# Background adaLN column jobs: when each weight tile is reduced after its load, and how finished v banks are evacuated

A Trainium2 kernel in Tile, reviewed for correctness before it was run.

## The reference

~~~python
import math
import jax, jax.numpy as jnp
from jax import lax
import numpy as np
D_MODEL = 2048
BATCH = 1
SEQ = 256
DEPTH = 1
SSM_WIDTH = D_MODEL // 2
SSM_GROUP = 16
SSM_GROUPS = SSM_WIDTH // SSM_GROUP
SSM_STATE = 64
DT_MIN = 0.001
DT_MAX = 0.1
ATTN_HEADS = 8
HEAD_DIM = 128
ATTN_WIDTH = ATTN_HEADS * HEAD_DIM
MOBA_BLOCK = 256
MOBA_TOPK = 3
Q_BLOCK = 128
REL_BUCKETS = 32
REL_MAX_DIST = 128
D_FF = 4 * D_MODEL
N_MOD = 6
EPS = 1e-6
NEG_INF = -1e30
IN_WIDTH = SSM_WIDTH + 3 * ATTN_WIDTH + 2 * D_MODEL
kernel_name = "hybrid_s5_moba_gated_block"
def rms_norm(x, g):
    x32 = x.astype(jnp.float32)
    y = x32 * lax.rsqrt(jnp.mean(x32 * x32, axis=-1, keepdims=True) + EPS)
    return (y * g.astype(jnp.float32)).astype(x.dtype)
def _ssm_combine(lhs, rhs):
    a_re1, a_im1, b_re1, b_im1 = lhs
    a_re2, a_im2, b_re2, b_im2 = rhs
    a_re = a_re2 * a_re1 - a_im2 * a_im1
    a_im = a_re2 * a_im1 + a_im2 * a_re1
    b_re = a_re2 * b_re1 - a_im2 * b_im1 + b_re2
    b_im = a_re2 * b_im1 + a_im2 * b_re1 + b_im2
    return (a_re, a_im, b_re, b_im)
def s5_branch(u, a_re, a_im, log_dt, b_re, b_im, c_re, c_im, d_skip, w_glu, b_glu):
    bsz, seq_len, _ = u.shape
    f32 = jnp.float32
    u32 = u.astype(f32).reshape(bsz, seq_len, SSM_GROUPS, SSM_GROUP)
    a_re = a_re.astype(f32)
    a_im = a_im.astype(f32)
    dt = jnp.exp(log_dt.astype(f32))[:, None]
    mag = jnp.exp(dt * a_re)
    abar_re = mag * jnp.cos(dt * a_im)
    abar_im = mag * jnp.sin(dt * a_im)
    den = a_re * a_re + a_im * a_im
    p_re = abar_re - 1.0
    f_re = (p_re * a_re + abar_im * a_im) / den
    f_im = (abar_im * a_re - p_re * a_im) / den
    b_re = b_re.astype(f32)
    b_im = b_im.astype(f32)
    bbar_re = f_re[..., None] * b_re - f_im[..., None] * b_im
    bbar_im = f_re[..., None] * b_im + f_im[..., None] * b_re
    bu_re = jnp.einsum('blgp,gnp->blgn', u32, bbar_re)
    bu_im = jnp.einsum('blgp,gnp->blgn', u32, bbar_im)
    a_seq_re = jnp.broadcast_to(abar_re, bu_re.shape)
    a_seq_im = jnp.broadcast_to(abar_im, bu_im.shape)
    _, _, s_re, s_im = lax.associative_scan(
        _ssm_combine, (a_seq_re, a_seq_im, bu_re, bu_im), axis=1)
    y = (jnp.einsum('blgn,gpn->blgp', s_re, c_re.astype(f32))
         - jnp.einsum('blgn,gpn->blgp', s_im, c_im.astype(f32)))
    y = y.reshape(bsz, seq_len, SSM_WIDTH) + d_skip.astype(f32) * u32.reshape(bsz, seq_len, SSM_WIDTH)
    y = jax.nn.gelu(y).astype(u.dtype)
    return y * jax.nn.sigmoid(y @ w_glu + b_glu)
def t5_bucket(rel):
    n = jnp.maximum(rel, 0)
    max_exact = REL_BUCKETS // 2
    nf = jnp.maximum(n, 1).astype(jnp.float32)
    large = max_exact + (jnp.log(nf / max_exact) / math.log(REL_MAX_DIST / max_exact)
                         * (REL_BUCKETS - max_exact)).astype(jnp.int32)
    large = jnp.minimum(large, REL_BUCKETS - 1)
    return jnp.where(n < max_exact, n, large)
def moba_attention(q, k, v, rel_bias):
    bsz, seq_len = q.shape[0], q.shape[1]
    n_blk = -(-seq_len // MOBA_BLOCK)
    pad = n_blk * MOBA_BLOCK - seq_len
    n_sel = min(MOBA_TOPK, n_blk - 1)
    q = q.transpose(0, 2, 1, 3)
    k = jnp.pad(k.transpose(0, 2, 1, 3), ((0, 0), (0, 0), (0, pad), (0, 0)))
    v = jnp.pad(v.transpose(0, 2, 1, 3), ((0, 0), (0, 0), (0, pad), (0, 0)))
    kb = k.reshape(bsz, ATTN_HEADS, n_blk, MOBA_BLOCK, HEAD_DIM)
    vb = v.reshape(bsz, ATTN_HEADS, n_blk, MOBA_BLOCK, HEAD_DIM)
    kmean = jnp.mean(kb.astype(jnp.float32), axis=3).astype(k.dtype)
    bias_table = rel_bias.T
    head_ix = jnp.arange(ATTN_HEADS)
    n_qblk = seq_len // Q_BLOCK
    scale = HEAD_DIM ** -0.5
    blk_off = jnp.arange(MOBA_BLOCK)
    def one_block(i):
        b = i // n_qblk
        q0 = (i % n_qblk) * Q_BLOCK
        own = q0 // MOBA_BLOCK
        qc = lax.dynamic_slice_in_dim(lax.dynamic_index_in_dim(q, b, 0, keepdims=False),
                                      q0, Q_BLOCK, axis=1)
        kb_b = lax.dynamic_index_in_dim(kb, b, 0, keepdims=False)
        vb_b = lax.dynamic_index_in_dim(vb, b, 0, keepdims=False)
        q_pos = q0 + jnp.arange(Q_BLOCK)
        k_own = lax.dynamic_index_in_dim(kb_b, own, 1, keepdims=False)
        v_own = lax.dynamic_index_in_dim(vb_b, own, 1, keepdims=False)
        rel_own = q_pos[:, None] - (own * MOBA_BLOCK + blk_off)[None, :]
        s_own = (jnp.einsum('hqd,hsd->hqs', qc, k_own).astype(jnp.float32) * scale
                 + bias_table[:, t5_bucket(rel_own)].astype(jnp.float32))
        s_own = jnp.where(rel_own[None] >= 0, s_own, NEG_INF)
        if n_sel == 0:
            p = jax.nn.softmax(s_own, axis=-1).astype(v.dtype)
            return jnp.einsum('hqs,hsd->hqd', p, v_own)
        gate = jnp.einsum('hqd,hnd->hqn', qc, kmean[b]).astype(jnp.float32)
        gate = jnp.where(jnp.arange(n_blk) < own, gate, NEG_INF)
        _, sel = lax.top_k(gate, n_sel)
        valid = jnp.arange(n_sel) < own
        kg = kb_b[head_ix[:, None, None], sel]
        vg = vb_b[head_ix[:, None, None], sel]
        rel_sel = q_pos[None, :, None, None] - (sel[..., None] * MOBA_BLOCK + blk_off)
        s_sel = (jnp.einsum('hqd,hqksd->hqks', qc, kg).astype(jnp.float32) * scale
                 + bias_table[head_ix[:, None, None, None], t5_bucket(rel_sel)].astype(jnp.float32))
        s_sel = jnp.where(valid[None, None, :, None], s_sel, NEG_INF)
        s = jnp.concatenate([s_sel.reshape(ATTN_HEADS, Q_BLOCK, n_sel * MOBA_BLOCK), s_own], axis=-1)
        p = jax.nn.softmax(s, axis=-1).astype(v.dtype)
        p_sel = p[..., :n_sel * MOBA_BLOCK].reshape(ATTN_HEADS, Q_BLOCK, n_sel, MOBA_BLOCK)
        return (jnp.einsum('hqks,hqksd->hqd', p_sel, vg)
                + jnp.einsum('hqs,hsd->hqd', p[..., n_sel * MOBA_BLOCK:], v_own))
    o = lax.map(one_block, jnp.arange(bsz * n_qblk))
    o = o.reshape(bsz, n_qblk, ATTN_HEADS, Q_BLOCK, HEAD_DIM).transpose(0, 1, 3, 2, 4)
    return o.reshape(bsz, seq_len, ATTN_WIDTH)
def setup_inputs(seed: int = 0) -> dict:
    key = jax.random.key(seed)
    ks = jax.random.split(key, 24)
    f32 = jnp.float32
    nrm = lambda k, shape, s: jax.random.normal(k, shape, f32) * s
    n_idx = jnp.arange(SSM_STATE, dtype=f32)
    a_re = -0.5 + nrm(ks[4], (DEPTH, SSM_GROUPS, SSM_STATE), 0.01)
    a_im = math.pi * n_idx + nrm(ks[5], (DEPTH, SSM_GROUPS, SSM_STATE), 0.01)
    log_dt = jax.random.uniform(ks[6], (DEPTH, SSM_GROUPS), f32,
                                math.log(DT_MIN), math.log(DT_MAX))
    return {
        "x": nrm(ks[0], (BATCH, SEQ, D_MODEL), 1.0),
        "c": nrm(ks[1], (BATCH, D_MODEL), 1.0),
        "rel_bias": nrm(ks[2], (REL_BUCKETS, ATTN_HEADS), 0.5),
        "w_ada": nrm(ks[3], (DEPTH, D_MODEL, N_MOD * D_MODEL), 0.5 * D_MODEL ** -0.5),
        "b_ada": nrm(ks[7], (DEPTH, N_MOD * D_MODEL), 0.02),
        "norm_mix_g": 1.0 + nrm(ks[8], (DEPTH, D_MODEL), 0.02),
        "w_in": nrm(ks[9], (DEPTH, D_MODEL, IN_WIDTH), D_MODEL ** -0.5),
        "ssm_a_re": a_re,
        "ssm_a_im": a_im,
        "ssm_log_dt": log_dt,
        "ssm_b_re": nrm(ks[10], (DEPTH, SSM_GROUPS, SSM_STATE, SSM_GROUP), (2 * SSM_GROUP) ** -0.5),
        "ssm_b_im": nrm(ks[11], (DEPTH, SSM_GROUPS, SSM_STATE, SSM_GROUP), (2 * SSM_GROUP) ** -0.5),
        "ssm_c_re": nrm(ks[12], (DEPTH, SSM_GROUPS, SSM_GROUP, SSM_STATE), (2 * SSM_STATE) ** -0.5),
        "ssm_c_im": nrm(ks[13], (DEPTH, SSM_GROUPS, SSM_GROUP, SSM_STATE), (2 * SSM_STATE) ** -0.5),
        "ssm_d": nrm(ks[14], (DEPTH, SSM_WIDTH), 1.0),
        "w_glu": nrm(ks[15], (DEPTH, SSM_WIDTH, SSM_WIDTH), SSM_WIDTH ** -0.5),
        "b_glu": nrm(ks[16], (DEPTH, SSM_WIDTH), 0.02),
        "w_proj_ssm": nrm(ks[17], (DEPTH, SSM_WIDTH, D_MODEL), SSM_WIDTH ** -0.5),
        "w_proj_attn": nrm(ks[18], (DEPTH, ATTN_WIDTH, D_MODEL), ATTN_WIDTH ** -0.5),
        "w_out": nrm(ks[19], (DEPTH, D_MODEL, D_MODEL), D_MODEL ** -0.5),
        "norm_mlp_g": 1.0 + nrm(ks[20], (DEPTH, D_MODEL), 0.02),
        "w_ff1": nrm(ks[21], (DEPTH, D_MODEL, D_FF), D_MODEL ** -0.5),
        "w_ff2": nrm(ks[22], (DEPTH, D_FF, D_MODEL), D_FF ** -0.5),
        "norm_final_g": 1.0 + nrm(ks[23], (D_MODEL,), 0.02),
    }
def reference(x, c, rel_bias, w_ada, b_ada, norm_mix_g, w_in, ssm_a_re, ssm_a_im, ssm_log_dt,
              ssm_b_re, ssm_b_im, ssm_c_re, ssm_c_im, ssm_d, w_glu, b_glu, w_proj_ssm,
              w_proj_attn, w_out, norm_mlp_g, w_ff1, w_ff2, norm_final_g):
    bsz, seq_len, _ = x.shape
    split_at = [SSM_WIDTH, SSM_WIDTH + ATTN_WIDTH, SSM_WIDTH + 2 * ATTN_WIDTH,
                SSM_WIDTH + 3 * ATTN_WIDTH, SSM_WIDTH + 3 * ATTN_WIDTH + D_MODEL]
    c_act = jax.nn.silu(c)
    for l in range(DEPTH):
        mod = c_act @ w_ada[l] + b_ada[l]
        sh1, sc1, g1, sh2, sc2, g2 = [m[:, None, :] for m in jnp.split(mod, N_MOD, axis=-1)]
        h = rms_norm(x, norm_mix_g[l]) * (1.0 + sc1) + sh1
        proj = h @ w_in[l]
        u, q, k, v, ga, gb = jnp.split(proj, split_at, axis=-1)
        y_ssm = s5_branch(u, ssm_a_re[l], ssm_a_im[l], ssm_log_dt[l], ssm_b_re[l], ssm_b_im[l],
                          ssm_c_re[l], ssm_c_im[l], ssm_d[l], w_glu[l], b_glu[l])
        shp = (bsz, seq_len, ATTN_HEADS, HEAD_DIM)
        y_att = moba_attention(q.reshape(shp), k.reshape(shp), v.reshape(shp), rel_bias)
        merged = (jax.nn.sigmoid(ga) * (y_ssm @ w_proj_ssm[l])
                  + jax.nn.sigmoid(gb) * (y_att @ w_proj_attn[l]))
        x = x + g1 * (merged @ w_out[l])
        h2 = rms_norm(x, norm_mlp_g[l]) * (1.0 + sc2) + sh2
        x = x + g2 * (jnp.square(jax.nn.relu(h2 @ w_ff1[l])) @ w_ff2[l])
    return rms_norm(x, norm_final_g)
_drawn_inputs = setup_inputs
def setup_inputs(seed=0):
    import zlib
    import numpy as np
    out = dict(_drawn_inputs(seed))
    spreads = {}
    factors = {'rel_bias': 3.412,
     'norm_mix_g': 8.0,
     'ssm_a_re': 64.0,
     'ssm_a_im': 64.0,
     'ssm_log_dt': 64.0,
     'ssm_b_re': 64.0,
     'ssm_b_im': 64.0,
     'ssm_c_re': 64.0,
     'ssm_c_im': 64.0,
     'w_glu': 2.732,
     'b_glu': 64.0,
     'norm_mlp_g': 6.184,
     'norm_final_g': 8.323}
    for name, (base, spread) in spreads.items():
        noise = np.random.default_rng([zlib.crc32(name.encode()), seed]).standard_normal(out[name].shape)
        drawn = base * np.exp(spread * noise) if base else spread * noise
        out[name] = __import__('jax').numpy.asarray(drawn.astype(out[name].dtype))
    for name, factor in factors.items():
        out[name] = (out[name] * factor).astype(out[name].dtype)
    return out
~~~

## The kernel before

This version passed the check below.

Parts that the change does not touch are left out, as marked.

~~~python
import math
from itertools import chain as chain_
from contextlib import ExitStack, nullcontext
import numpy as np
import concourse.bacc as bacc
import concourse.bass as bass
import concourse.tile as tile
from concourse import mybir
from concourse.bass_utils import run_bass_kernel_spmd as _run
from concourse.masks import make_identity
F32 = mybir.dt.float32
F32R = mybir.dt.float32r
I32 = mybir.dt.int32
AF = mybir.ActivationFunctionType
OP = mybir.AluOpType
AX = mybir.AxisListType
P = 128
S = 256
D = 2048
KT = D // P
DFF = 8192
H = 8
EPS = 1e-6
NEG = -1e30
MAGIC = 12582912.0
# ... lines 26 to 33 left out
GELU_A = math.sqrt(0.044715)
GELU_B = math.sqrt(2.0 / math.pi)
VL = 383
OFF = 300
HOT = 4000
# ... lines 39 to 41 left out
SC = 0.0
NS = 2
SL = 3
# ... lines 45 to 49 left out
RSA = 1.0
RS1 = .12
RS2 = .6
SEGS = ((2, 0, 2), (3, 0, 4), (4, 0, 4), (0, 2, 6), (1, 2, 6), (2, 2, 8), (3, 4, 8), (4, 4, 10), (0, 6, 10),
        (1, 6, 12), (2, 8, 12), (3, 8, 14), (4, 10, 16), (3, 14, 16), (0, 10, 16), (1, 12, 16), (2, 12, 16))
XP = ((0, 4), (4, 8), (8, 12), (12, 14), (14, 16))
RAT = 1.5
RSS = .43
RPA = .55
RWO = .62
RM = .55
NP = 4
NB = 10
VTT = 126
TW = 9
def _bucket_onehot():
    d = np.arange(256)
    nf = np.maximum(d, 1).astype(np.float32)
    large = 16 + (np.log(nf / np.float32(16)) / np.float32(math.log(8.0)) * np.float32(16)).astype(np.int32)
    b = np.where(d < 16, d, np.minimum(large, 31))
    oh = np.zeros((32, VL), np.float32)
    oh[b, 255 - d] = 1.0
    return oh
class Kern:
    def __init__(self, ctx, tc, a, out):
        self.tc, self.nc, self.a, self.out = tc, tc.nc, a, out
        e = ctx.enter_context
        self.cp = e(tc.tile_pool(name="cp", bufs=1))
        self.big = e(tc.tile_pool(name="big", bufs=1))
        self.wp = e(tc.tile_pool(name="wp", bufs=3))
        self.ps = e(tc.tile_pool(name="ps", bufs=1, space=bass.MemoryType.PSUM))
        self.dr = e(tc.tile_pool(name="dr", bufs=1, space=bass.MemoryType.DRAM))
        self.lanes = {}
        self.early = True
        self.sown = self.seed = None
        self.pool8 = None
        self.last = self.gate = self.hgate = self.agate = None
        self.gates = []
        self.done = []
        self.ring = [None] * 7
        self.tiles = 0
    def hot(self):
        return self.tc.high_priority(offset=HOT)
    def bank(self, name):
        return self.ps.tile([P, 512], F32, name=name, tag="mm", bufs=5)
    def four(self, name):
        if self.pool8 is None:
            return [self.bank(f"{name}{b}") for b in range(4)]
        self.pool8 = not self.pool8
        n = 1 if self.pool8 else 4
        return [(self.bank if b >= 4 - n else self.aux)(f"{name}{b}") for b in range(4)]
    def aux(self, name):
        return self.ps.tile([P, 512], F32, name=name, tag="ax", bufs=3)
    def tmp(self, name):
        return self.bank(name) if self.early else self.aux(name)
    def slot(self, tag, shape, dt=F32, name=None):
        return self.big.tile(shape, dt, name=name or tag, tag=tag, bufs=1)
    def a2(self, name):
        self.ahl = self.slot("AHL", [P, KT, 2, S], F32R, name=name)
        self.ah, self.al = self.ahl[:, :, 0, :], self.ahl[:, :, 1, :]
    def after(self, ins=None):
        return self.tc.issue_after(ins.ins) if ins else nullcontext()
    def pin(self, ins):
        return self.tc.keep_in_program_order(ins)
    def lane(self, name, jobs, rate, credit=0.0):
        self.lanes[name] = [list(jobs), rate, credit]
    def step(self):
        for ln in list(self.lanes.values()):
            ln[2] = min(ln[2] + ln[1], 3.0)
            while ln[0] and ln[2] >= 1.0:
                ln[2] -= 1.0
                ln[0].pop(0)()
    def flush(self, *names):
        for n in names or list(self.lanes):
            while self.lanes[n][0]:
                self.lanes[n][0].pop(0)()
    def raw(self):
        while True:
            e = self.ring.pop(0)
            if e is None:
                self.ring.append(e)
                return self.wp.tile([P, 1024], F32, name="wraw", tag="wraw", bufs=7)
            if self.tiles < e[1]:
                self.ring.append(e)
                return e[0]
    def lend(self, home, until):
        self.ring.append((home, until))
    def lend_x(self, kt, until):
        self.lend(self.x[:, kt:kt + 4, :].rearrange("p k s -> p (k s)"), until)
    def load(self, src, kt, c0):
        w = self.raw()
        self.tiles += 1
        with self.after(self.last if self.early else None):
            self.last = self.fetch = self.nc.sync.dma_start(w, src[kt * P:(kt + 1) * P, c0:c0 + 1024])
        return w
    def split(self, hi, lo, src):
        with self.after(self.hgate):
            h = self.nc.scalar.copy(hi, src)
        with self.after(self.gate):
            s = self.nc.vector.tensor_sub(lo, src, hi.bitcast(F32))
        self.done.append((s, h))
        return s
    def stream(self, src, kts, c0, homes=None):
        if kts is None:
            tiles = c0
        else:
            tiles = [(kt, c0) for kt in kts] if isinstance(c0, int) else [(kt, c) for kt in kts for c in c0]
        for n, (kt, c) in enumerate(tiles):
            with self.tc.high_priority(offset=OFF):
                w = self.load(src, kt, c)
                if homes and n in homes:
                    hi, lo = homes[n]()
                else:
                    hi = self.wp.tile([P, 1024], F32R, name="whi", tag="whi", bufs=4)
                    lo = self.wp.tile([P, 1024], F32R, name="wlo", tag="wlo", bufs=4)
                self.gate, self.hgate = self.gates.pop(0) if self.gates else (None, None)
                self.split(hi, lo, w)
                self.gate = self.hgate = None
# ... lines 168 to 178 left out
    def tile_t(self, banks, hi, lo, xh, xl, first, last, turn=None, blks=range(8)):
        nc = self.nc
        for blk in blks:
# ... lines 182 to 186 left out
            self.mm = nc.tensor.matmul(o, lo[:, c], xh, start=False, stop=last, skip_group_check=True)
    def gemm_t(self, src, kts, c0, xh, xl, koff=0, mid=None, seeds=None, pre=None, units=None):
        banks = self.seeded("pt", seeds)
        n = len(kts)
        for i, (kt, hi, lo) in enumerate(units or self.stream(src, kts, c0)):
            turn = pre(kt) if pre else None
            if mid and i == n // 2:
# ... lines 194 to 196 left out
    def gemm_2(self, src, kts, c0s, xh, xl, pre):
        banks = [[self.bank(f"pt{b}") for b in range(4)], [self.aux(f"pu{b}") for b in range(3)]]
        for i, (kt, hi, lo) in enumerate(self.stream(src, kts, c0s)):
# ... lines 200 to 203 left out
            if i == 1:
                pre((mm, self.mm))
                banks[1].append(self.bank("pu3"))
                self.tile_t(banks[1], hi, lo, x, y, True, last, blks=range(6, 8), turn=self.mm)
        return banks
    def stream2(self, src, kts, c0):
        for k0 in kts[::2]:
            with self.tc.high_priority(offset=OFF):
                w = self.wp.tile([P, 1024], F32, name="wraw", tag="wraw", bufs=7)
# ... lines 213 to 215 left out
                hi = self.wp.tile([P, 1024], F32R, name="whi", tag="whi", bufs=4)
                lo = self.wp.tile([P, 1024], F32R, name="wlo", tag="wlo", bufs=4)
                self.gate, self.hgate = self.gates.pop(0) if self.gates else (None, None)
                self.split(hi, lo, w)
                self.gate = self.hgate = None
# ... lines 221 to 248 left out
    def gemm_h(self, src, kts, c0, xh, xl, homes, tail, side=3, turns=((), ())):
# ... lines 250 to 260 left out
        for i, unit in enumerate(self.stream(src, kts, c0, homes)):
            if i == n - tail - 2:
                self.lanes["ada"][1] = 0.0
            for t in range(2):
                if t and i >= n - tail:
                    held.append((i,) + unit)
                    continue
                for s in range(2):
# ... lines 269 to 278 left out
    def gemm_e(self, src, kts, c0, xh, xl, homes, koff):
# ... lines 280 to 289 left out
        for i, unit in enumerate(self.stream(src, kts, c0, homes)):
            held.append((i,) + unit)
            for o, c in first:
                dot(o, 0, c, *held[-1])
# ... lines 294 to 296 left out
        for name, c in (("pe2", slice(0, 512)), ("pe3", slice(512, 768)), ("pe4", slice(768, 1024))):
            o = (self.aux(name) if name == "pe3" else self.bank(name))[:, 0:c.stop - c.start]
            for u in held:
                dot(o, 1, c, *u, last=last)
            then.append((o, c))
        yield then
    def tile_n(self, banks, hi, lo, kt, first, last, turn=None):
# ... lines 304 to 313 left out
    def gemm_n(self, src, kts, c0, xh, xl, koff=0, tail=1, seeds=None, pre=None, mid=None):
# ... lines 315 to 318 left out
        for i, unit in enumerate(self.stream(src, kts, c0)):
            u = (i,) + unit
            held.append(u)
            turn = pre(unit[0]) if pre else None
            if mid and i == n // 2:
# ... lines 324 to 351 left out
    def ada_one(self, kt, bank, dones, turns, behind=None):
# ... lines 353 to 355 left out
        for j in (1, 0):
            for i in range(2):
                w = own.pop(0) if own else self.wp.tile([P, 1024], F32, name="wraw", tag="wraw", bufs=7)
                with self.after(self.last):
                    self.last = nc.sync.dma_start(w, self.a["wa0"][kt, j, i])
                ws.append(w.rearrange("p (k n) -> p k n", k=8))
        for j in (1, 0):
            p = bank[:, P * j:P * (j + 1)]
# ... lines 364 to 377 left out
    def ada_two(self, dones):
# ... lines 379 to 382 left out
        def load(j, i):
            w = st[j, i] = own.pop(0)
            with self.after(self.last):
                self.last = nc.sync.dma_start(w, self.a["wa1"][j, i])
        def total(j, i):
            w = st.pop((j, i)).rearrange("p (k n) -> p k n", k=4)
            if i == 0 and j == 1:
                st["p"] = self.bank("adap")
# ... lines 391 to 406 left out
                    self.adap = nc.tensor.matmul(pc[:, k:k + 1], acc[:, k * P:(k + 1) * P], self.ones[:, 0:1],
                                                 start=True, stop=True, skip_group_check=True)
            dones[1 - j](pc)
            return self.adap
        return [(j, i) for j in (1, 0) for i in range(4)], load, total, finish
    def ada_job(self, vec, k0, n, done):
        nc, v = self.nc, self.nc.vector
        pc = self.cp.tile([P, 2 * n], F32, name="pc", tag=f"pc{n}", bufs=3)
        st = {}
        def load(i):
            w = st[i] = self.raw()
            r0 = vec * D + (k0 + i // 2) * P
            with self.after(self.last):
                ld = nc.sync.dma_start(w, self.a["wat"][r0:r0 + P, (i % 2) * 1024:(i % 2 + 1) * 1024])
            if self.early:
                self.last = ld
        def total(i):
            w = st.pop(i)
            with self.after(self.agate or self.done[-1][0]):
                v.scalar_tensor_tensor(w, w, 1.0, self.cb[:, (i % 2) * 1024:(i % 2 + 1) * 1024], op0=OP.mult,
                                       op1=OP.mult, accum_out=pc[:, i:i + 1])
            if i == 2 * n - 1:
                s = self.cp.tile([P, n], F32, name="pcs", tag=f"pcs{n}", bufs=2)
                v.tensor_add(s, pc[:, 0::2], pc[:, 1::2])
                done(s)
        return [(lambda i=i: load(i), lambda i=i: total(i)) for i in range(2 * n)]
    def ahead(self, units):
        def job(i):
            if i < len(units):
                units[i][0]()
            if i:
                units[i - 1][1]()
        return [lambda i=i: job(i) for i in range(len(units) + 1)]
    def cb_part(self, i, gate=None):
        p = self.aux("adab")
        for k in range(4):
            self.nc.tensor.transpose(p[:, k * P:(k + 1) * P], self.rc[:, 4 * i + k:4 * i + k + 1].to_broadcast([P, P]),
                                     self.ident)
        with self.after(gate):
            self.nc.scalar.copy(self.cb[:, 512 * i:512 * i + 512], p)
    def ada_bcast(self, cols, dst, gate=None):
        p = self.aux("adab")
        for i in range(4):
            with self.after(gate):
                self.nc.tensor.transpose(p[:, i * P:(i + 1) * P], cols[:, i:i + 1].to_broadcast([P, P]), self.ident)
        self.nc.scalar.copy(dst, p)
    def col(self, name, n):
        return self.cp.tile([P, n], F32, name=name, tag=name)
    def consts(self):
        nc, a = self.nc, self.a
        self.mpos = self.col("mpos", 1)
        nc.gpsimd.memset(self.mpos, MAGIC)
        self.half = self.col("half", 1)
        nc.gpsimd.memset(self.half, 0.5)
        self.mneg = self.col("mneg", 1)
        nc.gpsimd.memset(self.mneg, -MAGIC)
        self.hpi = self.col("hpi", 1)
        nc.gpsimd.memset(self.hpi, math.pi / 2)
        v = nc.vector
        self.rmask = self.col("rmask", 4)
        v.reduce_sum(self.rmask, self.ident.rearrange("p (h s c) -> p s h c", h=2, c=16), axis=AX.XY)
        self.id2 = self.col("id2", 64)
        v.tensor_add(self.id2, self.ident[:, 0:64], self.ident[:, 64:128])
        self.cvec = self.col("cvec", 64)
        nc.gpsimd.iota(self.cvec, pattern=[[1, 64]], base=-32, channel_multiplier=0,
                       allow_small_or_imprecise_dtypes=True)
    def rows(self):
# ... lines 474 to 486 left out
    def rstd(self, ss, n, name, base=None):
        nc = self.nc
        v = self.cp.tile([P, n], F32, name=name + "v", tag=name + "v")
        s = self.cp.tile([P, n], F32, name=name + "s", tag=name + "s")
        t = self.cp.tile([P, n], F32, name=name + "t", tag=name + "t")
# ... lines 492 to 535 left out
    def make_h0(self, kt, A, B):
        nc, v = self.nc, self.nc.vector
        h = self.big.tile([P, 2, S], F32, name="htmp", tag="htmp", bufs=1)
# ... lines 539 to 541 left out
        self.h0 = (v.tensor_sub(self.al[:, kt, :], h[:, 0], self.ah[:, kt, :].bitcast(F32)), hh)
        self.done.append(self.h0)
    def make_h1(self, kts, A, B):
        nc, v = self.nc, self.nc.vector
        for ks in self.pairs(kts):
            o = slice(ks[0], ks[-1] + 1)
            h = self.big.tile([P, 2, S], F32, name="htmp", tag="htmp", bufs=1)
# ... lines 549 to 554 left out
    def bias_prep(self):
# ... lines 556 to 558 left out
        rb = self.cp.tile([32, H], F32, name="rb", tag="rb")
# ... lines 560 to 566 left out
        self.scr = self.dr.tile([P, VL], F32, name="scr")
# ... lines 568 to 627 left out
    def ssm_sines(self, after):
# ... lines 629 to 637 left out
        AB = self.col("AB", 128)
        A = AB.rearrange("p (c k j) -> p c k j", c=2, k=2)
# ... lines 640 to 702 left out
    def parts(self, build, part):
        ops = []
        def job(i):
            if i == 0:
                ops.extend(build(part))
            with self.after(self.done[-1][0]):
                for op in ops[2 * i:2 * i + 2]:
                    op()
        return [lambda i=i: job(i) for i in range(3)]
    def ssm_build1(self, part):
        c = self.cmp
# ... lines 714 to 718 left out
        if part == 0:
            return self.cmul(c[:, 2], c[:, 3], self.fr, self.fi, c[:, 0], c[:, 1])
        elif part < 3:
            x = (c[:, 2], c[:, 3]) if part == 1 else (bp[:, 0, :, 3], bp[:, 1, :, 3])
            return self.cmul(bp[:, 0, :, 4 - part], bp[:, 1, :, 4 - part], *A1, *x)
# ... lines 724 to 772 left out
    def ssm_builds(self):
        return ([lambda: None] * 2
                + sum([self.parts(self.ssm_build1, i) for i in (0, 1)], [])
                + sum([self.parts(self.ssm_build3, i) for i in (0, 1)], []) + self.ssm_build4() + [self.bias_load]
                + sum([self.parts(self.ssm_build1, i) for i in (2, 3)], [])
                + [lambda i=i, b=b: self.ssm_build2(i, b) for i in range(2) for b in range(4)])
    def pairs(self, kts):
# ... lines 780 to 792 left out
    def make_h(self, kts, A, B):
        nc = self.nc
        for ks in self.pairs(kts):
            h = self.big.tile([P, 2, S], F32, name="htmp", tag="htmp", bufs=1)
# ... lines 797 to 801 left out
    def attn1(self, h):
# ... lines 803 to 809 left out
        st = self.cp.tile([P, 6], F32, name="ast", tag="ast", bufs=2)
# ... lines 811 to 834 left out
    def attn_jobs(self):
        def job(*fs):
            def run():
                for f, h in fs:
                    f(h)
            return run
        jobs = [job((self.attn1, 0)), job((self.attn1, 1))]
        for h in range(H):
            jobs.append(job((self.attn2, h)))
            jobs.append(job((self.attn3, h), (self.attn1, h + 2)) if h + 2 < H else job((self.attn3, h)))
        return jobs
    def hop(self, out, q):
# ... lines 847 to 944 left out
    def ssm_gelu(self):
        nc, v = self.nc, self.nc.vector
        for h in range(4):
            y = self.U2[:, h, :]
            t = self.big.tile([P, 512], F32, name="gt", tag="htmp", bufs=1)
# ... lines 950 to 955 left out
    def body(self):
# ... lines 957 to 990 left out
        def mod1(k0, n):
            return (self.ada_job(1, k0, n, fin_scale(1, A1, lambda: self.gmix, k0, n))
                    + self.ada_job(0, k0, n, fin_shift(0, B1, k0, n)))
        def mod2(ch):
            return (self.ada_job(4, 4 * ch, 4, fin_scale(4, A2, lambda: self.gmlp, 4 * ch, 4))
                    + self.ada_job(3, 4 * ch, 4, lambda acc: (fin_shift(3, B2, 4 * ch, 4)(acc), mods.add(ch))))
        mods = set()
        win = a["w_in"][0]
# ... lines 999 to 1024 left out
        def second(i):
            with self.tc.high_priority(offset=OF1):
# ... lines 1027 to 1033 left out
                if i == 1:
                    for w in self.vt:
                        self.lend(w, 34)
                    self.lane("ada", self.ahead(chain) + late, R0, -.3)
                    turns["a"] = self.scopy
                if i == 3:
# ... lines 1040 to 1052 left out
        def u_home():
            if self.uT is None:
                self.uT = self.slot("S3", [P, 4, 8, 64], name="uT")
            return [(self.uT[:, :, 2 * b:2 * b + 2, :], lambda p: p.rearrange("p (k c s) -> p s k c", k=2, s=4))
                    for b in range(4)]
        def g_home(part):
            if part and "p" not in gpart:
                gpart["p"] = self.slot("S4", [P, 2, 1024], name="gp")
            if not part:
                self.ga = self.slot("X16", [P, 2, 2, 1024], name="ga")
            t = gpart["p"] if part else self.ga[:, 0]
            return [(t[:, b // 2, (b % 2) * 512:(b % 2 + 1) * 512], lambda p: p) for b in range(4)]
        gpart = {}
        def evac(homes, banks, after=None):
            for (d, view), bank in zip(homes, banks):
                with self.hot(), self.after(after):
                    after = nc.scalar.copy(d, view(bank))
            return after
        held = []
        def late_evac(after):
            if held:
                return evac(*held.pop(), after=after)
        g1t = {}
        def gcol(vec, ch, acc):
            s = self.cp.tile([P, 4], F32, name="gc", tag=f"gc{ch}", bufs=1)
            v.tensor_add(s, acc, self.bada[vec][:, 4 * ch:4 * ch + 4])
            return s
        def fin_g1(ch):
            def f(acc):
                g1t[ch] = gcol(2, ch, acc)
            return f
        def g1_row(ch):
            while ch not in g1t:
                self.lanes["ada"][0].pop(0)()
            if ch == 0:
                g1t["t"] = self.slot("S4", [P, D], name="g1b")
            self.ada_bcast(g1t[ch], g1t["t"][:, ch * 512:(ch + 1) * 512])
        late = self.ahead(sum([self.ada_job(2, 4 * ch, 4, fin_g1(ch)) for ch in range(4)], [])
                          + mod2(0) + mod2(1) + mod2(2) + mod2(3))
        ready = {0, 1}
        def need(kt):
            while kt not in ready:
                self.lanes["ada"][0].pop(0)()
        cols = (1024, 2048, 3072, 0, 4096)
        begun = set()
        homes = (lambda: qk_home(0), lambda: qk_home(1), v_home, u_home, lambda: g_home(True))
        def sow(which):
            self.sown = self.seeded("pn" if which in (2, 4) else "pt", homes[which]())
            return self.seed
        def qkvu(which, k0, k1, pre=None, after=None, hold=True):
            old = homes[which]() if which in begun else None
            gemm = self.gemm_n if which in (2, 4) else self.gemm_t
            pre = pre or need
            def hook(kt):
                turn = pre(kt)
                if kt == k0 + 2:
                    c = late_evac(self.hcast if k0 == 2 and which == 0 else self.done[-1][1])
                    if after in begun and self.pool8 is not None:
                        with self.after(c):
                            self.gates = [(None, c), (None, sow(after))]
                    elif c:
                        self.gates = [(None, c)]
                return turn
            banks = gemm(win, range(k0, k1), cols[which], self.ah, self.al, seeds=old, pre=hook)
            begun.add(which)
            out = (g_home(False) if which == 4 and k1 == KT else homes[which](), banks)
            if hold:
                held.append(out)
            elif which == 4:
                swap(out, homes[3]())
            else:
                evac(*out)
        def swap(out, seeds):
            self.sown, c = [], None
            for (d, view), bank, (old, sv) in zip(*out, seeds):
                with self.hot():
                    n = self.bank("pt")
                    self.sown.append(n)
                    with self.after(c):
                        c = nc.scalar.copy(sv(n), old)
                    with self.after(c):
                        c = nc.scalar.copy(d, view(bank))
        def units_ug(pre):
            order = [(3, 0), (3, 1), (4, 0), (4, 1), (3, 2), (3, 3), (4, 2), (4, 3)]
            banks = {}
            for i, (kt, hi, lo) in enumerate(self.stream(win, None, [(kt, cols[w]) for w, kt in order])):
                w = order[i][0]
                turn = pre(kt)
                if i == 0:
                    self.gates = [(None, late_evac(turns["a"]))]
                if w not in banks:
                    banks[w] = self.four("pn" if w == 4 else "pt")
                if w == 4:
                    self.tile_n(banks[w], hi, lo, kt, kt == 0, kt == 3, turn)
                else:
                    self.tile_t(banks[w], hi, lo, self.ah[:, kt, :], self.al[:, kt, :], kt == 0, kt == 3, turn)
                if i == 7:
                    with self.after(evac(u_home(), banks[3], self.done[-1][1])):
                        self.gates = [(None, sow(0)), (None, None), (self.hsplit, None)]
            held.append((g_home(True), banks[4]))
            begun.update((3, 4))
        def fin_h(k0):
            fin = fin_shift(0, B1, k0, 2)
            def f(acc):
# ... lines 1157 to 1163 left out
                if k0 == 4:
                    self.lanes["ada"][1] = R1
                if k0 == KT - 2:
                    self.lanes["ada"][1] = R3
                    self.lanes["ssm"][1] = SR2
            return f
        chain = sum([self.ada_job(1, k0, 2, fin_scale(1, A1, lambda: self.gmix, k0, 2))
                     + self.ada_job(0, k0, 2, fin_h(k0)) for k0 in range(4, KT, 2)], [])
        self.lane("ada", [], 0.0)
        pairs = self.gemm_2(win, range(2), cols[0:2], self.ah, self.al, one)
        self.gates = [(None, None)] * 2
        for w in range(2):
            c = evac(qk_home(w), pairs[w])
            begun.add(w)
        self.gates.append((None, c))
        turn = {}
        def early(kt):
# ... lines 1181 to 1196 left out
        for n, u in enumerate(SEGS):
# ... lines 1198 to 1209 left out
            if n == 14:
                self.lanes["ada"][1] = R4
        self.flush("ssm", "tab")
        ga = self.ga
# ... lines 1214 to 1225 left out
        for b in range(4):
# ... lines 1227 to 1229 left out
            if b:
                bgl.append(lambda b=b: self.ssm_ys(b - 1))
            if b < 2:
                bgl.append(lambda b=b: table(b + 2))
        bgl.append(lambda: self.ssm_ys(3))
        bgl.append(self.ssm_gelu)
        bgl.append(self.hop_out)
        self.lane("m", self.attn_jobs() + [self.ssm_start], RAT, -2.0)
        self.lanes["ada"][1] = RS0
        def to_ssm():
            self.flush("m")
            self.lane("m", bgl, RSS)
            self.lanes["ada"][1] = RSA
        for i in range(1, 4):
            if i > 1:
                self.lanes["ada"][1] = RS1 if i == 2 else RS2
            dst, c0 = ((ga, 4096), (ga, 5120), (gb, 6144), (gb, 7168))[i]
            banks = self.gemm_n(win, range(KT), c0, self.ah, self.al, mid=to_ssm if i == 1 else None)
            for b in range(4):
                nc.scalar.copy(dst[:, i % 2, b // 2, (b % 2) * 512:(b % 2 + 1) * 512], banks[b])
        self.flush("m")
        self.lanes["ada"][1] = RPA
        def sig(t, q):
            d = t[:, q // 2, q % 2]
# ... lines 1254 to 1275 left out
        self.gates = [self.done[-1]]
        units = self.stream(a["w_glu"][0], range(8), 0)
        units = chain_([next(units)], units)
        gated(*part, self.done[-1][0])
        banks = self.gemm_t(a["w_glu"][0], range(8), 0, yy[:, 0], yy[:, 1], units=units)
        gg = self.slot("QT", [P, 2, 8, S], F32R, name="gg")
        sg = self.slot("T", [P, 4, 2, S], name="sg")
# ... lines 1283 to 1311 left out
        self.lane("x", self.load_x(), .25, -.5)
        self.lane("g1", [lambda ch=ch: g1_row(ch) for ch in range(4)], .25)
        self.lanes["ada"][1] = RWO
        x1 = self.x
        xs = self.slot("S1", [P, 2, D], name="xs")
# ... lines 1317 to 1351 left out
        rs2, self.turned = {}, {}
        def scale2(c, t):
            o, i_ = xs[:, t, c * 512:(c + 1) * 512], x1[:, t, c * 512:(c + 1) * 512]
            return v.tensor_scalar(o, i_, rs2[t], None, op0=OP.mult)
        scaled, roots = {}, {}
        def norm2(t, turn):
            add1(t)
            turn()
            with self.hot():
                ss = self.col(f"ss2{t}", 1)
                self.pin(v.reduce_sum(ss, sq[:, 4 * t:4 * t + 4], axis=AX.X))
                rs2[t] = self.rstd(ss, 1, f"r2{t}")
                roots[t] = self.sq_last
                scaled[t] = [scale2(c, t) for c in range(2)][0]
                trh = []
                for c in range(2):
                    trh.append(self.tmp("trh"))
                    for k in range(4):
                        kt = 4 * c + k
                        self.turned[2 * t + c] = nc.tensor.transpose(
                            trh[c][:, k * P:(k + 1) * P], xs[:, t, kt * P:(kt + 1) * P], self.ident)
            def piece(c):
                tk = slice(t * P, (t + 1) * P)
                with self.hot():
                    h = self.big.tile([P, 4, P], F32, name="htmp", tag="htmp", bufs=1)
                    for k in range(4):
                        kt = 4 * c + k
                        nc.scalar.activation(h[:, k], trh[c][:, k * P:(k + 1) * P], AF.Identity,
                                             scale=A2[:, kt:kt + 1], bias=B2[:, kt:kt + 1])
                    self.split(mh[:, 4 * c:4 * c + 4, tk], ml[:, 4 * c:4 * c + 4, tk], h)
                return self.done[-1]
            return piece
        while not mods >= {0, 1}:
            self.lanes["ada"][0].pop(0)()
        piece0 = norm2(0, lambda: None)
        h00 = piece0(0)
        next(parts)
        h01 = []
        piece1 = norm2(1, lambda: h01.append(piece0(1)))
        h01 = h01[0]
        piece1(0)
        h1 = piece1(1)[0]
        self.gates = [(None, None)] + [(scaled[0], None)] * 2 + [(scaled[0], roots[0])] * 2 + [(h01[0], h00[1])]
        self.gates += [(scaled[1], self.square), (scaled[1], roots[1])]
        g2b = self.slot("S3", [P, D], name="g2b")
        def fin_g2(ch):
            return lambda acc: self.ada_bcast(gcol(5, ch, acc), g2b[:, ch * 512:(ch + 1) * 512])
        late2 = self.ahead(sum([self.ada_job(5, 4 * ch, 4, fin_g2(ch)) for ch in range(4)], []))
        w1, w2 = a["w_ff1"][0], a["w_ff2"][0]
        ffs = {}
        def ff0(part):
            f = ffs[0] = self.slot("QT", [P, 2, 8, S], F32R, name="ff")
            self.pool8 = False
            banks = self.gemm_n(w1, range(8, KT), 0, self.ah, self.al)
            for b in range(4):
                t, s = b // 2, b % 2
                y = part[:, 2 * b:2 * b + 2].rearrange("p k s -> p (k s)")
                v.tensor_add(y, y, banks[b])
                nc.scalar.activation(y, y, AF.Relu)
                p = self.aux("trf")
                for k in range(4):
                    nc.tensor.transpose(p[:, k * P:(k + 1) * P], y[:, k * P:(k + 1) * P], self.ident)
                nc.scalar.activation(y, p, AF.Square)
                o = f[:, :, 4 * s:4 * s + 4, t * P:(t + 1) * P]
                self.split(o[:, 0], o[:, 1], y.rearrange("p (k s) -> p k s", s=P))
        def ff1(g, part=None):
            f = ffs[g] = self.slot(("VT", "QT")[(1 - g if g < 2 else g) % 2], [P, 2, 8, S], F32R, name="ff")
            fr = part if part is not None else self.slot(("T", "SV")[g % 2], [P, 8, S], name="fr")
            for i in range(2):
                banks = self.gemm_w(w1, range(8 if part is not None else 0, KT), g * 1024 + i * 512, self.ahl)
                for b in range(4):
                    j = 4 * i + b
                    if part is not None:
                        v.tensor_add(fr[:, j], fr[:, j], banks[b][:, S:2 * S])
                    else:
                        nc.scalar.copy(fr[:, j], banks[b][:, S:2 * S])
                    v.tensor_add(fr[:, j], fr[:, j], banks[b][:, 0:S])
                for b in range(2):
                    s = slice(4 * i + 2 * b, 4 * i + 2 * b + 2)
                    nc.scalar.activation(fr[:, s], fr[:, s], AF.Relu)
                    nc.scalar.activation(fr[:, s], fr[:, s], AF.Square)
# ... lines 1433 to 1458 left out
        def ff2(g):
            f = ffs.pop(g)
            for cg in range(1 if g == 7 else 2):
                banks = self.gemm_n(w2, range(8 * g, 8 * g + 8), cg * 1024, f[:, 0], f[:, 1], koff=8 * g)
# ... lines 1463 to 1465 left out
                for b in range(4):
                    t, c = b // 2, slice(cg * 1024 + (b % 2) * 512, cg * 1024 + (b % 2) * 512 + 512)
                    d = acc[:, t, c]
                    if g == 1:
                        nc.scalar.copy(d, banks[b])
                    elif g < 7:
                        v.tensor_add(d, d, banks[b])
                        if g == 6:
# ... lines 1474 to 1477 left out
                        v.tensor_mul(x1[:, t, c], x1[:, t, c], gfb[:, c])
            if g == 7:
                for t in range(2):
                    for j, (o, c) in enumerate(next(halves) if t else half):
                        if j == 1 + t:
                            bases[t] = self.rest(fq[:, 4 * t:4 * t + 3 + t], f"fb{t}")
                        last2(t, o, slice(1024 + c.start, 1024 + c.stop), t * 4 + 2 + j, self.pin if t else None)
                    final(t)
        parts = []
        self.lanes["ada"][1] = 0.0
        for g in range(NP):
            part = self.slot(("S4", "T", "SV", "S5")[g], [P, 8, S], name="part")
            if g == 2:
                self.pool8 = False
            if g == 0:
                halves = self.gemm_h(w1, range(0, 8), 0, mh, ml, self.homes(4, ("VT", "QT")), 8,
                                     turns=(((5, 3),), ()))
                for t in range(2):
                    banks = next(halves)
                    for b in (2 * t, 2 * t + 1):
                        nc.scalar.copy(part[:, 2 * b:2 * b + 2, :].rearrange("p k s -> p (k s)"), banks[b])
            for i in range(2 if g else 0):
                banks = self.gemm_w(w1, range(0, 8), g * 1024 + i * 512, self.ahl)
                for b in range(4):
                    with self.hot():
                        nc.scalar.copy(part[:, 4 * i + b], banks[b][:, S:2 * S])
                        v.tensor_add(part[:, 4 * i + b], part[:, 4 * i + b], banks[b][:, 0:S])
            parts.append(part)
            if g == 0:
                self.gates = []
                self.agate = h1
                for job in range(4):
                    if self.lanes["ada"][0]:
                        self.lanes["ada"][0].pop(0)()
                self.agate = None
                self.lanes["ada"][1] = max(RM, len(self.lanes["ada"][0]) / (8 * NP - 8))
                with self.after(h1):
                    for c in (2, 3):
                        for t in range(2):
                            scale2(c, t)
                self.put_h(xs, range(8, KT))
        self.flush()
        self.make_h(range(8, KT), A2, B2)
        self.lane("ada", late2, 0.3)
        acc = None
        for i, g in enumerate((1, 0, 2, 3, 4, 5, 6, 7)):
            if g:
                ff1(g, parts[g] if g < NP else None)
            else:
                ff0(parts[0])
            if i == 0:
                continue
            if i == 1:
                acc = self.slot("S1", [P, 2, D], name="y2")
            if g == 3:
                gfb = self.slot("S5", [P, D], name="gfb")
                fz = self.slot("RT", [P, 2, 1024], name="fz")
                nc.gpsimd.dma_start(gfb, a["norm_final_g"].rearrange("(o d) -> o d", o=1).to_broadcast([P, D]))
            if g == 6:
                self.flush()
            ff2((1, 0, 2, 3, 4, 5, 6)[i - 1])
        with self.after(self.done[-1][1]):
            nc.scalar.activation(self.col("dum2", 1), self.eps, AF.Sqrt)
        ff2(7)
_INS = ["x", "rel_bias", "w_in", "w_glu", "w_proj_ssm", "w_proj_attn", "w_out", "w_ff1", "w_ff2", "norm_final_g"]
def _layouts(i):
    f = lambda n: np.asarray(i[n])[0]
# ... lines 1545 to 1560 left out
def kernel(**inputs):
# ... lines 1562 to 1566 left out
    for name, arr in host.items():
        arrays[f"in_{name}_dram"] = arr
        aps[name] = nc.dram_tensor(f"in_{name}_dram", arr.shape, mybir.dt.from_np(arr.dtype),
                                   kind="ExternalInput").ap()
    out = nc.dram_tensor("out_0_dram", (1, S, D), F32, kind="ExternalOutput").ap()
# ... lines 1572 to 1576 left out
~~~

## The change

The modulation GEMVs run as background jobs that share the `wraw` ring with the weight stream. Each late job used to load one tile and reduce the tile of the job before it, so at low lane rates a loaded tile held its slot for many steps. The new `soon` loads a tile and queues its reduction in `self.due`. `settle` emits that reduction at the next `step`, or at once under `pull` and `flush`. A v segment that is not held back now also uses the interleaved `swap`, which saves v while it seeds the banks for the following u segment.

~~~diff
--- before.py
+++ after.py
@@ -79,8 +79,9 @@
         self.wp = e(tc.tile_pool(name="wp", bufs=3))
         self.ps = e(tc.tile_pool(name="ps", bufs=1, space=bass.MemoryType.PSUM))
         self.dr = e(tc.tile_pool(name="dr", bufs=1, space=bass.MemoryType.DRAM))
         self.lanes = {}
+        self.due = []
         self.early = True
         self.sown = self.seed = None
         self.pool8 = None
         self.last = self.gate = self.hgate = self.agate = None
@@ -113,8 +114,9 @@
         return self.tc.keep_in_program_order(ins)
     def lane(self, name, jobs, rate, credit=0.0):
         self.lanes[name] = [list(jobs), rate, credit]
     def step(self):
+        self.settle()
         for ln in list(self.lanes.values()):
             ln[2] = min(ln[2] + ln[1], 3.0)
             while ln[0] and ln[2] >= 1.0:
                 ln[2] -= 1.0
@@ -122,8 +124,9 @@
     def flush(self, *names):
         for n in names or list(self.lanes):
             while self.lanes[n][0]:
                 self.lanes[n][0].pop(0)()
+                self.settle()
     def raw(self):
         while True:
             e = self.ring.pop(0)
             if e is None:
@@ -436,8 +439,20 @@
                 units[i][0]()
             if i:
                 units[i - 1][1]()
         return [lambda i=i: job(i) for i in range(len(units) + 1)]
+    def soon(self, units):
+        def job(u):
+            u[0]()
+            self.due.append(u[1])
+        return [lambda u=u: job(u) for u in units]
+    def settle(self):
+        due, self.due = self.due, []
+        for f in due:
+            f()
+    def pull(self):
+        self.lanes["ada"][0].pop(0)()
+        self.settle()
     def cb_part(self, i, gate=None):
         p = self.aux("adab")
         for k in range(4):
             self.nc.tensor.transpose(p[:, k * P:(k + 1) * P], self.rc[:, 4 * i + k:4 * i + k + 1].to_broadcast([P, P]),
@@ -1082,18 +1097,18 @@
                 g1t[ch] = gcol(2, ch, acc)
             return f
         def g1_row(ch):
             while ch not in g1t:
-                self.lanes["ada"][0].pop(0)()
+                self.pull()
             if ch == 0:
                 g1t["t"] = self.slot("S4", [P, D], name="g1b")
             self.ada_bcast(g1t[ch], g1t["t"][:, ch * 512:(ch + 1) * 512])
-        late = self.ahead(sum([self.ada_job(2, 4 * ch, 4, fin_g1(ch)) for ch in range(4)], [])
+        late = self.soon(sum([self.ada_job(2, 4 * ch, 4, fin_g1(ch)) for ch in range(4)], [])
                           + mod2(0) + mod2(1) + mod2(2) + mod2(3))
         ready = {0, 1}
         def need(kt):
             while kt not in ready:
-                self.lanes["ada"][0].pop(0)()
+                self.pull()
         cols = (1024, 2048, 3072, 0, 4096)
         begun = set()
         homes = (lambda: qk_home(0), lambda: qk_home(1), v_home, u_home, lambda: g_home(True))
         def sow(which):
@@ -1117,9 +1132,9 @@
             begun.add(which)
             out = (g_home(False) if which == 4 and k1 == KT else homes[which](), banks)
             if hold:
                 held.append(out)
-            elif which == 4:
+            elif which in (2, 4):
                 swap(out, homes[3]())
             else:
                 evac(*out)
         def swap(out, seeds):
@@ -1381,9 +1396,9 @@
                     self.split(mh[:, 4 * c:4 * c + 4, tk], ml[:, 4 * c:4 * c + 4, tk], h)
                 return self.done[-1]
             return piece
         while not mods >= {0, 1}:
-            self.lanes["ada"][0].pop(0)()
+            self.pull()
         piece0 = norm2(0, lambda: None)
         h00 = piece0(0)
         next(parts)
         h01 = []
@@ -1395,9 +1410,9 @@
         self.gates += [(scaled[1], self.square), (scaled[1], roots[1])]
         g2b = self.slot("S3", [P, D], name="g2b")
         def fin_g2(ch):
             return lambda acc: self.ada_bcast(gcol(5, ch, acc), g2b[:, ch * 512:(ch + 1) * 512])
-        late2 = self.ahead(sum([self.ada_job(5, 4 * ch, 4, fin_g2(ch)) for ch in range(4)], []))
+        late2 = self.soon(sum([self.ada_job(5, 4 * ch, 4, fin_g2(ch)) for ch in range(4)], []))
         w1, w2 = a["w_ff1"][0], a["w_ff2"][0]
         ffs = {}
         def ff0(part):
             f = ffs[0] = self.slot("QT", [P, 2, 8, S], F32R, name="ff")
@@ -1507,9 +1522,9 @@
                 self.gates = []
                 self.agate = h1
                 for job in range(4):
                     if self.lanes["ada"][0]:
-                        self.lanes["ada"][0].pop(0)()
+                        self.pull()
                 self.agate = None
                 self.lanes["ada"][1] = max(RM, len(self.lanes["ada"][0]) / (8 * NP - 8))
                 with self.after(h1):
                     for c in (2, 3):
~~~

## The check

The check is the build for the chip, then a run in the instruction-level simulator with its race detector on. The run must end, and the outputs must be finite and agree with the reference within bounds. The ways it can end:

A. it passes
B. a data race: two accesses to the same memory (SBUF, PSUM or DRAM) that nothing orders, a PSUM bank conflict among them
C. a semaphore race: a wait that different increments can meet, or an increment or clear that is not ordered with a wait and can change what the wait sees
D. deadlock or hang: instructions wait on each other for ever, whether the build finds the cycle, the simulator stops, or the run times out
E. NaN or inf turns up in an output or on the way
F. wrong values: finite, but they differ from the reference by more than the check allows
G. a read of memory that was never written or still holds another tile's data, or an access out of bounds
H. the build refuses the kernel: no space, an operand or instruction that the hardware rules do not allow, or a check of the builder such as low-precision accumulation
I. the chip stops the program with an error

## The review, before the run

**Order of load and reduction.** `job(u)` calls `u[0]()` and appends `u[1]`; `settle` detaches the list before running it, so nothing runs twice. Load and `scalar_tensor_tensor` use the same tile object in program order, so the data dependency is tracked. `soon` makes n jobs where `ahead` made n+1. No visible code relies on the extra job.

**wraw slots, 7 buffers.** Each reduction is placed after `self.done[-1][0]`, a recent split. A cycle would need more than seven raw tiles between an ada load and its reduction. At .12 per step the old form left about eight steps between them; the new form leaves one. Slot pressure therefore falls. The four jobs under `self.agate = h1` are now load and reduction together, with the reduction ordered after `h1`, which depends on none of those loads.

**Lent tiles.** A ring entry returned by `raw` may be a lent home. The reduction now follows within one step, so reuse or expiry of that home before the read is less likely than before.

**Pulling from an empty lane.** `pull` pops before it settles, so it would raise if the wanted reduction were queued and the lane empty.
- `g1_row` waits on the first 32 late jobs, and 64 `mod2` jobs follow them.
- `mods >= {0, 1}` needs 64 of 96 jobs, and 32 follow.
- `need` waits only on `chain`, which still uses `ahead`.

All three are safe.

**PSUM.** `fin_g2` calls `ada_bcast`, which takes one `ax` bank, now from `settle`. A gemm may hold all three `ax` banks at that moment. The transposes then wait for its evacuation, as they could before. No added edge makes that gemm wait on them.

**late2.** This lane has 32 jobs at .3, about 107 steps. If every raw tile gives one step, about 160 steps precede the flush at `g == 6`, so the last reduction settles in time.

**swap for which == 2.** Interior v segments (2,2,8) and (2,8,12) are both followed by u, so seeding from `homes[3]()` matches. Each iteration allocates one `mm` bank and then evacuates one old bank, so five buffers suffice. If the last segment (2,12,16) reaches this branch, v is still saved, but `self.sown` is left holding u seeds. The next `gemm_n` has `seeds=None`. It should start its groups fresh and overwrite them, but `seeded` and the start flags are in omitted lines.

**Least trusted: `flush` with an empty lane and a queued reduction.** `settle` sits inside `while self.lanes[n][0]`. If the last ada load is popped by the final `step` before `self.flush()`, nothing settles. `make_h(range(8, KT), A2, B2)` would then read `B2[:, 12:16]` before `fin_shift(3, ...)` writes it.

The rate is `max(RM, len / (8 * NP - 8))`, that is len/24. Groups 1 to 3 give 24 raw tiles. If the second term wins, the last pop lands on step 24 whenever the carried credit is below the rate.

The known rates give about 8 + 2 + 9.6 + 22 + 13 = 55 pops before the MLP. R3, R4 and RS0, which are not shown, add perhaps 10 to 25. That leaves roughly 12 to 27 jobs after the four pulls. At 13 or fewer, RM = .55 governs and the lane usually empties a step or more early, so the queue settles. Above 13 the hole is reachable. It also needs exactly one step per raw tile in `gemm_w`, which is omitted. The result would be NaN through the bias columns. This suspicion is not closed by a visible line, but it needs several conditions to coincide.

**Numerics.** Each reduction and the final add are unchanged. Only their position in the program moves.

Chances: A 0.58, B 0.01, C 0.01, D 0.06, E 0.13, F 0.08, G 0.10, H 0.02, I 0.01.

Forecast: A.

## The result

The version read memory that it had not written, or went out of bounds.

~~~text
RuntimeError: Attempt to read data for sbuf tensor B2_113 (id: 24) accessed memory that's uninitialized
~~~

## The repair

A later version passed the same check. Against the failing version:

~~~diff
--- before.py
+++ after.py
@@ -116,18 +116,19 @@
         self.lanes[name] = [list(jobs), rate, credit]
     def step(self):
         self.settle()
         for ln in list(self.lanes.values()):
             ln[2] = min(ln[2] + ln[1], 3.0)
             while ln[0] and ln[2] >= 1.0:
                 ln[2] -= 1.0
                 ln[0].pop(0)()
     def flush(self, *names):
+        self.settle()
         for n in names or list(self.lanes):
             while self.lanes[n][0]:
                 self.lanes[n][0].pop(0)()
                 self.settle()
     def raw(self):
         while True:
             e = self.ring.pop(0)
             if e is None:
                 self.ring.append(e)
@@ -1108,38 +1109,38 @@
         def need(kt):
             while kt not in ready:
                 self.pull()
         cols = (1024, 2048, 3072, 0, 4096)
         begun = set()
         homes = (lambda: qk_home(0), lambda: qk_home(1), v_home, u_home, lambda: g_home(True))
         def sow(which):
             self.sown = self.seeded("pn" if which in (2, 4) else "pt", homes[which]())
             return self.seed
-        def qkvu(which, k0, k1, pre=None, after=None, hold=True):
+        def qkvu(which, k0, k1, pre=None, after=None, hold=True, nxt=None):
             old = homes[which]() if which in begun else None
             gemm = self.gemm_n if which in (2, 4) else self.gemm_t
             pre = pre or need
             def hook(kt):
                 turn = pre(kt)
                 if kt == k0 + 2:
                     c = late_evac(self.hcast if k0 == 2 and which == 0 else self.done[-1][1])
                     if after in begun and self.pool8 is not None:
                         with self.after(c):
                             self.gates = [(None, c), (None, sow(after))]
                     elif c:
                         self.gates = [(None, c)]
                 return turn
             banks = gemm(win, range(k0, k1), cols[which], self.ah, self.al, seeds=old, pre=hook)
             begun.add(which)
             out = (g_home(False) if which == 4 and k1 == KT else homes[which](), banks)
             if hold:
                 held.append(out)
-            elif which in (2, 4):
+            elif nxt == 3:
                 swap(out, homes[3]())
             else:
                 evac(*out)
         def swap(out, seeds):
             self.sown, c = [], None
             for (d, view), bank, (old, sv) in zip(*out, seeds):
                 with self.hot():
                     n = self.bank("pt")
                     self.sown.append(n)
@@ -1209,19 +1210,19 @@
                   1.0)
         self.lane("ssm", [lambda: None] * SL + [self.ssm_load_bc, cc] + self.ssm_builds()[2:], SR1, SC)
         self.pool8 = True
         for n, u in enumerate(SEGS):
             if n == 0:
                 qkvu(*u, pre=early)
                 units_ug(early)
             if n < 3:
                 continue
-            qkvu(*u, after=SEGS[n + 1][0] if n < NB else None, hold=n < NB)
+            qkvu(*u, after=SEGS[n + 1][0] if n < NB else None, hold=n < NB, nxt=SEGS[n + 1][0] if n + 1 < len(SEGS) else None)
             if n == 13:
                 self.hop_in()
                 self.lane("tab", [lambda: None] * 4 + [lambda: self.ssm_table(0), lambda: self.ssm_table(1),
                                                        lambda: self.ssm_trigs((0, 1))], 0.7)
             if n == NB:
                 self.pool8 = None
             if n == 14:
                 self.lanes["ada"][1] = R4
         self.flush("ssm", "tab")
~~~

## Which parts matter

Each of these was run through the same check:

- only the part of the repair at lines 125 to 125 (from `for n in names or list(self.lanes):`) of the failing version: passed the check
- only the part of the repair at lines 1117 to 1117 (from `def qkvu(which, k0, k1, pre=None, after=None, hold=True):`) of the failing version: read memory that it had not written, or went out of bounds, as before

## Why

**The fault.** `soon` splits each background job in two. Its `job(u)` emits the load and then runs `self.due.append(u[1])`, so the reduction waits in `self.due` until `settle` runs. `flush` calls `settle` only after a pop:

`while self.lanes[n][0]:`
`self.lanes[n][0].pop(0)()`
`self.settle()`

If every lane it drains is already empty while `self.due` still holds a reduction, `flush` does nothing and returns. In the old `ahead` there were n+1 jobs, and the last of them was the final reduction. An empty lane therefore meant that every reduction had been emitted. With `soon` it means only that every load has been emitted.

**Order of events.**
- `late` has 32 jobs for g1 and 64 for `mod2`. The last is the eighth tile of vector 3 in `mod2(3)`. Its reduction calls `done(s)`, which runs `fin_shift(3, B2, 4 * ch, 4)` with ch = 3, and so, by its arguments, covers `B2[:, 12:16]`.
- `step` settles first and pops afterwards. A job popped by the last `step` before `self.flush()` leaves its reduction in `self.due`.
- `self.flush()` finds the lane empty. `self.make_h(range(8, KT), A2, B2)` is emitted next and needs the shift columns up to 15, which no instruction has written yet.
- A later `step` would emit the reduction after that read. Tile orders conflicting accesses by program order, so the read comes first, and the simulator reports `B2_113 (id: 24)` as uninitialized.

The name in the message fits this. The scale of each chunk is reduced before its shift, so only B2 is left short. The earlier readers of B2 are guarded by `while not mods >= {0, 1}` with `self.pull()`, which settles at once.

**Why the last pop falls there.** The rate is `max(RM, len(self.lanes["ada"][0]) / (8 * NP - 8))`, with 8 * 4 - 8 = 24. If groups 1 to 3 give 24 steps and the rate is len/24, the lane empties on step 24 whenever the carried credit is below one rate, rounding aside. At 13 jobs RM governs: 24 × .55 = 13.2 and 23 × .55 = 12.65. The last pop is still step 24 when the credit is below .35. The rate is built to finish about when the loop does.

**The repair.** The line that cures it is `self.settle()` at the top of `flush`. When `flush` returns, the first `settle` has emptied `self.due`, and every later pop settles again. The reduction now precedes `make_h` in program order, so the missing write is supplied and the check is not merely silenced. The run with only this part passed.

**What has nothing to do with it.** The run with only the `qkvu` signature change failed as before. The `elif nxt == 3` branch and the new argument in the call were not run alone. The flush-only run kept `elif which in (2, 4)` and passed, so they are not needed. Their effect is that the last segment, (2, 12, 16), which has no successor, evacuates plainly instead of seeding banks for a u segment.

**Not settled.** The message names neither the columns nor the reading instruction. The body of `gemm_w`, the rates R3, R4 and RS0, and hence the number of jobs left and the credit, are not shown. That the last pop came from a `step` follows from the cure: a non-empty lane at `flush` would have settled by itself.

## On a chip

Yes, it would do harm: `make_h` would read whatever bytes those B2 columns held before, and the shift for the last quarter of the MLP input would be wrong, most likely with no error raised. This rests on the order of instructions in the code; nothing shown describes what a chip does on a read of unwritten SBUF.

## The review in hindsight

The review found the exact place. It said that `settle` sits inside `while self.lanes[n][0]`, that nothing settles if the last load is popped by the final `step`, and that `make_h` would then read `B2[:, 12:16]`. It still forecast A at 0.58, and it expected NaN, giving E more than G.

The first step that went wrong is "No visible code relies on the extra job." The visible pair `self.flush()` and `make_h(range(8, KT), A2, B2)` relies on it, since in `ahead` the extra job is the last reduction.

The second is "it needs several conditions to coincide." The review had itself written the rate as len/24 over 24 tiles. Such a rate aims the last pop at the last step, so the hole is close to the designed outcome. "At 13 or fewer, RM = .55 governs and the lane usually empties a step or more early" leaves a gap at 13: after 23 steps the credit gained is 12.65, so any carried credit below .35 puts the last pop on step 24. The exact count did depend on omitted lines, and the review said so.

As for the letter, the simulator reports this read of unwritten bytes itself, which is G, before any NaN could reach an output.

A small flaw: (2,2,8) is segment 5, which is held because 5 < `NB`, so it never reaches `swap`; the call that says `hold=n < NB` was among the omitted lines and is printed only with the repair.

## What to carry to other kernels

When a job is split so that its second half waits in a side list, every drain point must empty that list even if the job queue is already empty. Check each place that took "queue empty" to mean "work done", and read what is emitted right after it. If a rate is computed to finish a queue on the last step, treat the case where the last pop is the last step as the normal one.
